# A change to a kernel

A Trainium2 kernel in Tile. Each change is traced through the code before it is run; then its result is given, and at the end why.

## The inputs

From the reference program:

~~~python
D_MODEL = 2048
BATCH = 1
SEQ = 512
DEPTH = 1
EPS = 1e-6
D_MIX = 2 * D_MODEL
CONV_K = 4
CHUNK = 128
SSD_WIDTH = D_MIX // 2
SSD_HEAD_DIM = 64
SSD_HEADS = SSD_WIDTH // SSD_HEAD_DIM
SSD_GROUPS = 8
SSD_STATE = 128
SSD_XBC = SSD_WIDTH + 2 * SSD_GROUPS * SSD_STATE
LRU_WIDTH = D_MIX // 4
LRU_BLOCKS = 16
LRU_BLOCK = LRU_WIDTH // LRU_BLOCKS
LRU_C = 8.0
MLSTM_WIDTH = D_MIX // 4
MLSTM_HEADS = 4
MLSTM_HEAD_DIM = MLSTM_WIDTH // MLSTM_HEADS
MLSTM_QKV_BLOCK = 4
MLSTM_NBLK = MLSTM_WIDTH // MLSTM_QKV_BLOCK
MLSTM_KSCALE = MLSTM_HEAD_DIM ** -0.5
D_FF = ((8 * D_MODEL + 3 * 256 - 1) // (3 * 256)) * 256
IN_SIZES = (SSD_WIDTH, SSD_XBC, SSD_HEADS, LRU_WIDTH, LRU_WIDTH, MLSTM_WIDTH, MLSTM_WIDTH)
D_IN = sum(IN_SIZES)
IN_SPLITS = [sum(IN_SIZES[:i + 1]) for i in range(len(IN_SIZES) - 1)]
kernel_name = "hymba_ssd_rglru_mlstm_hybrid"
_first_inputs = setup_inputs
_narrow_inputs = setup_inputs
~~~

The reference program's inputs, by name, type and shape:

~~~text
x: float32 [1, 512, 2048]
norm1_w: float32 [1, 2048]
w_in: float32 [1, 2048, 10272]
ssd_conv_w: float32 [1, 4, 4096]
ssd_conv_b: float32 [1, 4096]
ssd_dt_bias: float32 [1, 32]
ssd_a_log: float32 [1, 32]
ssd_d: float32 [1, 32]
ssd_norm_w: float32 [1, 2048]
lru_conv_w: float32 [1, 4, 1024]
lru_conv_b: float32 [1, 1024]
lru_w_a: float32 [1, 16, 64, 64]
lru_b_a: float32 [1, 1024]
lru_w_x: float32 [1, 16, 64, 64]
lru_b_x: float32 [1, 1024]
lru_lambda: float32 [1, 1024]
ml_conv_w: float32 [1, 4, 1024]
ml_conv_b: float32 [1, 1024]
ml_w_q: float32 [1, 256, 4, 4]
ml_w_k: float32 [1, 256, 4, 4]
ml_w_v: float32 [1, 256, 4, 4]
ml_w_if: float32 [1, 3072, 8]
ml_b_if: float32 [1, 8]
ml_norm_w: float32 [1, 1024]
w_out: float32 [1, 4096, 2048]
norm2_w: float32 [1, 2048]
w_gate_up: float32 [1, 2048, 11264]
w_down: float32 [1, 5632, 2048]
norm_f_w: float32 [2048]
~~~

## The kernel

This version passes the check below. Parts that the changes do not touch are left out, as marked.

~~~python
from contextlib import ExitStack
import numpy as np
import concourse.bass as bass
import concourse.tile as tile
from concourse import mybir
F32 = mybir.dt.float32
F32R = mybir.dt.float32r
AF = mybir.ActivationFunctionType
ALU = mybir.AluOpType
PSUM = bass.MemoryType.PSUM
DRAM = bass.MemoryType.DRAM
P = 128
T = 512
NCH = 4
KD = 16
NF = 44
FB = 4
NB = NF // FB
NG = 8
EPS = 1e-6
BIG = 3.0e38
GELU_C = 0.7978845608028654
V_N1, V_N2, V_NF = 0, 16, 32
V_SCW, V_SCB = 48, 176
V_LCW, V_LCB = 208, 240
V_MCW, V_MCB = 248, 280
V_SN, V_D = 288, 304
V_BA, V_BX, V_LAM, V_MN = 320, 328, 336, 344
NV = 352
LRU_AT = (0, 0, 1, 2, 4, 6)
YA_EARLY = 16
def unit_order():
    o = []
    for g in range(NG):
        o += [("B", g), ("C", g), ("X", 2 * g), ("X", 2 * g + 1), ("Z", 2 * g), ("Z", 2 * g + 1)]
    lru = [[("LG", i), ("LX", i)] for i in range(8)]
    o += sum(lru[:LRU_AT[0]], []) + [("MX", i) for i in range(8)] + sum(lru[LRU_AT[0]:LRU_AT[1]], [])
    for h in range(4):
        o += [("MO", 2 * h), ("MO", 2 * h + 1)] + sum(lru[LRU_AT[1 + h]:LRU_AT[2 + h]], [])
    return o + sum(lru[LRU_AT[5]:], [])
FIRST = dict(Z=0, X=2048, B=4096, C=5120, LG=6176, LX=7200, MX=8224, MO=9248)
C_DT = 6144
UNITS = unit_order()
def trunk(tc, A, out):
    nc = tc.nc
    sync, act, dve, pool, pe = nc.sync, nc.scalar, nc.vector, nc.gpsimd, nc.tensor
    ctx = ExitStack()
    const = ctx.enter_context(tc.tile_pool(name="const", bufs=1))
    wpool = ctx.enter_context(tc.tile_pool(name="wpool", bufs=1))
    dram = ctx.enter_context(tc.tile_pool(name="dram", bufs=1, space=DRAM))
    ps_mm = ctx.enter_context(tc.tile_pool(name="ps_mm", bufs=3, space=PSUM))
    ps_sm = ctx.enter_context(tc.tile_pool(name="ps_sm", bufs=5, space=PSUM))
    def bank(name):
        return ps_sm.tile([P, T], F32, name=name, tag="sm")
    def tt(eng, o, a, b, op):
        eng.tensor_tensor(out=o, in0=a, in1=b, op=op)
    def stt(o, a, s, b, op0, op1):
        dve.scalar_tensor_tensor(out=o, in0=a, scalar=s, in1=b, op0=op0, op1=op1)
    def actf(o, a, f, **kw):
        act.activation(out=o, in_=a, func=f, **kw)
    vecs = const.tile([P, NV], F32, name="vecs")
    sync.dma_start(out=vecs, in_=A["vecs"])
    rows = const.tile([36, 4], F32, name="rows")
    cmat = const.tile([P, 2 * P + 36 + 32], F32, name="cmat")
    ident, negmask, sel, sel32 = cmat[:, 0:P], cmat[:, P:2 * P], cmat[:, 2 * P:2 * P + 36], cmat[:, 2 * P + 36:]
    ones = const.tile([P, P], F32, name="ones")
    pool.memset(ones, 1.0)
    one4 = const.tile([P, P], F32, name="one4")
# ... lines 69 to 71 left out
    eps = const.tile([P, 1], F32, name="eps")
    pool.memset(eps, EPS)
    half = const.tile([P, NV], F32, name="half")
    def vc(i, n=1):
        return vecs[:, i:i + n]
    def hv(i, n=1):
        return half[:, i:i + n]
    loaded = {}
    def load(src, h, ahead=False):
        early = isinstance(src, int)
        if early and not ahead and (src, h) in loaded:
            return loaded.pop((src, h))
        r = wpool.tile([P, 8 * P], F32, name="raw", tag="raw", bufs=3)
        s = A["w_in"][src] if early else src
        sync.dma_start(out=r, in_=s[:, h * 8 * P:(h + 1) * 8 * P])
        if ahead:
            loaded[src, h] = r
        return r
    def weights(src):
        parts = []
        for h in range(2):
            r = load(src, h)
            hi = wpool.tile([P, 8 * P], F32R, name="whi", tag="whi", bufs=3)
            lo = wpool.tile([P, 8 * P], F32R, name="wlo", tag="wlo", bufs=3)
            actf(hi, r, AF.Copy)
            tt(dve, lo, r, hi.bitcast(F32), ALU.subtract)
            parts.append((hi, lo))
        return [tuple(x[:, k % 8 * P:(k % 8 + 1) * P] for x in parts[k // 8]) for k in range(16)]
    def product(ps, w, xs, cols=slice(0, T)):
        n = len(w)
        for k in range(n):
            (wh, wl), (xh, xl) = w[k], xs[k]
            pe.matmul(ps, lhsT=wh, rhs=xh[:, cols], start=k == 0, stop=False)
            pe.matmul(ps, lhsT=wh, rhs=xl[:, cols], start=False, stop=False)
            pe.matmul(ps, lhsT=wl, rhs=xh[:, cols], start=False, stop=k == n - 1)
    def unit(src, xs):
        ps = ps_mm.tile([P, T], F32, name="mm", tag="mm")
        product(ps, weights(src), xs)
        return ps
    def split_scaled(pl, x, w, tag):
        hi = pl.tile([P, T], F32R, name=tag + "h", tag=tag + "h")
        lo = pl.tile([P, T], F32R, name=tag + "l", tag=tag + "l")
        actf(hi, x, AF.Copy, scale=w)
        stt(lo, x, w, hi.bitcast(F32), ALU.mult, ALU.subtract)
        return hi, lo
    def split(pl, x, tag):
        hi = pl.tile([P, T], F32R, name=tag + "h", tag=tag + "h")
        lo = pl.tile([P, T], F32R, name=tag + "l", tag=tag + "l")
        actf(hi, x, AF.Copy)
        tt(dve, lo, x, hi.bitcast(F32), ALU.subtract)
        return hi, lo
    def mean_rsqrt(ps, n, pl, tag):
        r = pl.tile([P, n], F32, name=tag, tag=tag)
        actf(r, ps[:, 0:n], AF.Sqrt, scale=1.0 / (KD * P), bias=eps)
        dve.reciprocal(out=r, in_=r)
        return r
    def chunk_cumsum(o, x, n):
        for c in range(NCH):
            s = slice(c * P, (c + 1) * P)
            dve.tensor_tensor_scan(out=o[:, s], data0=ones[0:n, :], data1=x[:, s], initial=0.0,
                                   op0=ALU.mult, op1=ALU.add)
    def log1p_exp_neg(e, n, w, pl, **kw):
        r = pl.tile([n, w], F32, name="l1_r", **kw)
        p = pl.tile([n, w], F32, name="l1_p", **kw)
        r2 = pl.tile([n, w], F32, name="l1_r2", **kw)
        dve.tensor_scalar(out=p, in0=e, scalar1=2.0, scalar2=None, op0=ALU.add)
        dve.reciprocal(out=r, in_=p)
# ... lines 139 to 146 left out
    upool_cm = tc.tile_pool(name="upool", bufs=16, reuse_waits="tile")
    upool = upool_cm.__enter__()
    mix_cm = tc.tile_pool(name="mix", bufs=2, reuse_waits="tile")
    mix = mix_cm.__enter__()
    u = []
    with tc.tile_pool(name="start", bufs=1, side="right", reuse_waits="tile") as st:
        wdt = st.tile([P, KD, 32], F32, name="wdt")
# ... lines 154 to 156 left out
        for q in range(4):
            xq = st.tile([P, 4, T], F32, name=f"xq{q}")
# ... lines 159 to 169 left out
            for k in range(4 * q, 4 * q + 4):
                hi = upool.tile([P, T], F32R, name="uh", tag="uh")
                lo = upool.tile([P, T], F32R, name="ul", tag="ul")
                if k % 2:
                    pool.tensor_scalar(out=hi, in0=xq[:, k % 4], scalar1=vc(V_N1 + k), scalar2=None, op0=ALU.mult)
                else:
                    actf(hi, xq[:, k % 4], AF.Copy, scale=vc(V_N1 + k))
                stt(lo, xq[:, k % 4], vc(V_N1 + k), hi.bitcast(F32), ALU.mult, ALU.subtract)
                u.append((hi, lo))
            sq = st.tile([P, 4, T], F32, name="sqq", tag="sqq", bufs=2)
            actf(sq, xq, AF.Square)
            for j in range(4):
                pe.matmul(ps_q[32 * j:32 * j + 32, :], lhsT=ones[:, 0:32], rhs=sq[:, j], start=q == 0, stop=q == 3)
        part = st.tile([P, T], F32, name="part", tag="part", bufs=2)
        actf(part, ps_q, AF.Copy)
        ps = bank("ps_rs")
        pe.matmul(ps, lhsT=one4, rhs=part, start=True, stop=True)
        rsb = mean_rsqrt(ps, T, const, "rsb")
        part = st.tile([P, T], F32, name="part", tag="part", bufs=2)
        actf(part, ps_t, AF.Copy)
        ps_t = bank("ps_t2")
        pe.matmul(ps_t[0:32, :], lhsT=sel32, rhs=part, start=True, stop=True)
    dve.tensor_scalar(out=half, in0=vecs, scalar1=0.5, scalar2=None, op0=ALU.mult)
    index = {n: i for i, n in enumerate(UNITS)}
    def project(kind, i):
        return unit(index[kind, i], u)
    def conv(ps, w, b, tile_i, ntiles, silu, dst):
        cin, o = dst
# ... lines 198 to 200 left out
        a = mix.tile([P, T], F32, name="cacc", tag="cacc") if silu else o
# ... lines 202 to 204 left out
        if silu:
            t = mix.tile([P, T], F32, name="ct", tag="t0")
# ... lines 207 to 209 left out
    def new_cin():
        return mix.tile([P, T + 3], F32, name="cin", tag="cin")
    y_dram = [dram.tile([P, T], F32, name=f"y{i}") for i in range(32)]
    stat_d = dram.tile([NG, T], F32, name="stat_d")
    with tc.tile_pool(name="ssd", bufs=2, side="right", reuse_waits="tile") as sp:
        dx = sp.tile([32, T], F32, name="dx", tag="csb", bufs=7)
        dl = sp.tile([32, T], F32, name="dl", tag="csb", bufs=7)
# ... lines 217 to 222 left out
        an = const.tile([32, 1], F32, name="an")
# ... lines 224 to 226 left out
        cs = sp.tile([32, T], F32, name="cs", tag="csb", bufs=7)
        chunk_cumsum(cs, dx, 32)
        cend = const.tile([32, NCH], F32, name="cend")
        dve.tensor_copy(cend, cs[:, P - 1::P])
        cs_d = dram.tile([32, T], F32, name="cs_d")
        cend_d = dram.tile([32, NCH], F32, name="cend_d")
        sync.dma_start(out=cs_d, in_=cs)
        sync.dma_start(out=cend_d, in_=cend)
        ps = bank("ps_tok")
        for i, src in enumerate((dl, cs)):
# ... lines 237 to 239 left out
        tok = sp.tile([P, 2, NCH, 32], F32, name="tok", bufs=1)
        dve.tensor_copy(tok.rearrange("p a c h -> p (a c h)"), ps[:, 0:256])
        dt_tok, cs_tok = tok[:, 0], tok[:, 1]
        cend_b = sp.tile([P, 32, NCH], F32, name="cend_b", bufs=1)
        sync.dma_start(out=cend_b.rearrange("p h c -> p (h c)"),
                       in_=cend_d.rearrange("h c -> (h c)").unsqueeze(0).to_broadcast([P, 32 * NCH]))
        wtok = sp.tile([P, NCH, 32], F32, name="wtok", bufs=1)
# ... lines 247 to 249 left out
        dec = sp.tile([P, NCH, 32], F32, name="dec", bufs=1)
        actf(dec, cend_b.rearrange("p h c -> p c h"), AF.Exp)
        for g in range(NG):
            bT = conv(project("B", g), V_SCW, V_SCB, 16 + g, 32, True, (new_cin(), sp.tile([P, T], F32, name="bT")))
            cT = conv(project("C", g), V_SCW, V_SCB, 24 + g, 32, True, (new_cin(), sp.tile([P, T], F32, name="cT")))
            xsT = [conv(project("X", 2 * g + j), V_SCW, V_SCB, 2 * g + j, 32, True,
                        (new_cin(), sp.tile([P, T], F32, name="xsT", tag="xsT", bufs=3))) for j in range(2)]
            zs = []
            for j in range(2):
                ps = project("Z", 2 * g + j)
                zh = mix.tile([P, T], F32, name="zh", tag="cacc")
                tt(dve, zh, ps, rsb, ALU.mult)
                z = sp.tile([P, T], F32, name="zs", tag="zs", bufs=3)
# ... lines 263 to 268 left out
            btok = sp.tile([P, NCH, P], F32, name="btok", bufs=1)
# ... lines 270 to 274 left out
            sc = sp.tile([P, T], F32, name="sc", bufs=1)
            actf(sc, ps_s, AF.Copy)
            gsum = None
            for j in range(2):
# ... lines 279 to 282 left out
                xd = sp.tile([P, NCH, P], F32, name="xd")
                xw = sp.tile([P, NCH - 1, P], F32, name="xw")
# ... lines 285 to 292 left out
                hs = sp.tile([P, NCH - 1, P], F32, name="hs", bufs=1)
# ... lines 294 to 299 left out
                ecs = sp.tile([P, T], F32, name="ecs")
                ps_d = bank("ps_d")
                es = []
                for i in range(2):
                    h = h0 + i
                    e = sp.tile([P, T], F32, name="csb", tag="csb", bufs=7)
# ... lines 306 to 322 left out
                y = sp.tile([P, T], F32, name="y")
# ... lines 324 to 328 left out
                sq = sp.tile([P, T], F32, name="gsq")
# ... lines 330 to 338 left out
            gs = sp.tile([P, P], F32, name="gs", bufs=1)
            actf(gs, ps[:, 0:P], AF.Copy)
            sync.dma_start(out=stat_d[g].rearrange("(c t) -> c t", c=NCH), in_=gs[0:P:32, :])
        gst = const.tile([P, 32], F32, name="gst")
        sync.dma_start(out=gst, in_=stat_d.rearrange("g (a b) -> (g a) b", b=32))
        actf(gst, gst, AF.Sqrt, scale=1.0 / 256, bias=eps)
        dve.reciprocal(out=gst, in_=gst)
        grs_d = dram.tile([NG, T], F32, name="grs_d")
        sync.dma_start(out=grs_d.rearrange("g (a b) -> (g a) b", b=32), in_=gst)
    sp2 = const.tile([P, 2, 8], F32, name="sp2")
    se = const.tile([P, 8], F32, name="se")
# ... lines 350 to 356 left out
    def lru(i):
        ps = project("LG", i)
        ge = mix.tile([P, T], F32, name="ge")
        gv = mix.tile([P, T], F32, name="gv", tag="cacc")
        tt(dve, ge, ps, rsb, ALU.mult)
        actf(gv, ge, AF.Square)
        dve.tensor_scalar(out=gv, in0=gv, scalar1=0.044715, scalar2=1.0, op0=ALU.mult, op1=ALU.add)
        tt(pool, gv, gv, ge, ALU.mult)
        actf(gv, gv, AF.Tanh, scale=GELU_C)
        stt(ge, gv, 1.0, ge, ALU.add, ALU.mult)
        xc = mix.tile([P, T], F32, name="xc", bufs=1)
        conv(project("LX", i), V_LCW, V_LCB, i, 8, False, (new_cin(), xc))
        lbd = mix.tile([P, 2, P], F32, name="lbd", bufs=1)
        sync.dma_start(out=lbd.rearrange("p a b -> p (a b)"), in_=A["lru_bd"][i])
        tr = mix.tile([P, T], F32, name="tr", bufs=1)
        ti = mix.tile([P, T], F32, name="ti", bufs=1)
        for k, (o, b) in enumerate(((tr, V_BA), (ti, V_BX))):
            ps = bank("ps_l")
            pe.matmul(ps, lhsT=lbd[:, k, :], rhs=xc, start=True, stop=True)
            actf(o, ps, AF.Sigmoid, bias=vc(b + i))
        tt(dve, xc, xc, ti, ALU.mult)
        th, q = ti, tr
        a = mix.tile([P, T], F32, name="la", tag="t0")
        m = mix.tile([P, T], F32, name="lm", tag="cacc")
        actf(a, tr, AF.Exp, scale=sp2[:, 1, i:i + 1])
        actf(th, tr, AF.Tanh, scale=sp2[:, 0, i:i + 1])
        actf(q, a, AF.Identity, bias=ones[:, 0:1])
        tt(dve, m, th, q, ALU.mult)
        stt(m, a, -1.0, m, ALU.add, ALU.add)
        tt(dve, m, m, q, ALU.mult)
        stt(a, m, -0.5, a, ALU.mult, ALU.add)
        actf(th, th, AF.Sqrt)
        stt(q, a, 1.0, th, ALU.add, ALU.mult)
        tt(pool, xc, xc, q, ALU.mult)
        hh = mix.tile([P, T], F32, name="hh", tag="cacc")
        dve.tensor_tensor_scan(out=hh, data0=a, data1=xc, initial=0.0, op0=ALU.mult, op1=ALU.add)
        stt(ge, hh, 0.5, ge, ALU.mult, ALU.mult)
        sync.dma_start(out=y_dram[16 + i], in_=ge)
    for i in range(LRU_AT[0]):
        lru(i)
    with tc.tile_pool(name="ml", bufs=1, side="right", reuse_waits="tile") as mp:
        mx, mc = [], []
        for i in range(8):
            cin = mp.tile([P, T + 3], F32, name=f"mx{i}")
            o = mp.tile([P, T], F32, name=f"mc{i}")
# ... lines 402 to 406 left out
        wif = mp.tile([P, 3, 8, 4, 8], F32, name="wif", tag="va")
        sync.dma_start(out=wif.rearrange("p a b c d -> p (a b c d)"), in_=A["w_if"])
        w4 = mp.tile([P, 5, 8, 4], F32, name="w4")
# ... lines 410 to 413 left out
        weff = mp.tile([P, 2, 8, 32], F32, name="weff", tag="tot")
# ... lines 415 to 418 left out
        ps = bank("ps_ga")
# ... lines 420 to 424 left out
        gsum = mp.tile([P, T], F32, name="gsum", tag="w", bufs=9)
        actf(gsum, ps, AF.Copy)
        ps = bank("ps_gs")
        pe.matmul(ps[0:36, :], lhsT=sel, rhs=gsum, start=True, stop=True)
        def row(n):
            return mp.tile([4, T], F32, name=n, tag="w", bufs=9)
        ig, lf, t1 = row("ig"), row("lf"), row("t1")
# ... lines 432 to 439 left out
        G = [row(n) for n in ("a_r", "si_r", "em_r", "pw_r")]
        a_r, si_r, em_r, pw_r = G
        tt(dve, a_r, ig, bc, ALU.subtract)
        R = lp
        m = mp.tile([4, NCH], F32, name="m")
# ... lines 445 to 455 left out
        actf(si_r, si_r, AF.Exp, scale=-1.0)
        actf(em_r, em_r, AF.Exp, scale=-1.0)
        actf(pw_r, pw_r, AF.Exp)
        R_d = dram.tile([4, T], F32, name="R_d")
        sync.dma_start(out=R_d, in_=R)
        so = mp.tile([4, NCH], F32, name="so")
        dve.tensor_copy(so, si_r[:, P - 1::P])
        so_d = dram.tile([4, NCH], F32, name="so_d")
        sync.dma_start(out=so_d, in_=so)
        sold = mp.tile([P, 4 * NCH], F32, name="sold")
        sync.dma_start(out=sold, in_=so_d.rearrange("h c -> (h c)").unsqueeze(0).to_broadcast([P, 4 * NCH]))
        ps = bank("ps_gt")
# ... lines 468 to 471 left out
        gt = mp.tile([P, 4, NCH, 4], F32, name="gt")
        dve.tensor_copy(gt.rearrange("p k c h -> p (k c h)"), ps[:, 0:64])
        for h in range(4):
            gates = []
            for e in range(2):
                og = mp.tile([P, T], F32, name="og", tag="og", bufs=2)
# ... lines 478 to 481 left out
            bdv = mp.tile([P, 2, P], F32, name="bdv")
            sync.dma_start(out=bdv.rearrange("p a b -> p (a b)"), in_=A["ml_bdv"][h])
            Rb = mp.tile([P, T], F32, name="Rb", tag="w", bufs=9)
            sync.dma_start(out=Rb, in_=R_d[h:h + 1, :].to_broadcast([P, T]))
            qT, kT, kt = [], [], []
            for e in range(2):
                i = 2 * h + e
                q = mp.tile([P, T], F32, name="qT", tag="w", bufs=9)
                k = mp.tile([P, T], F32, name="kT", tag="w", bufs=9)
                for j in range(4):
                    mcj = mc[i]
                    if j:
                        mcj = mp.tile([P, T], F32, name="mcj", tag="mcj", bufs=3)
# ... lines 495 to 506 left out
                kk = mp.tile([P, NCH - 1, P], F32, name="kt", tag="w", bufs=9)
# ... lines 508 to 511 left out
            va = mp.tile([P, NCH, 258], F32, name="va")
# ... lines 513 to 532 left out
            tot = mp.tile([P, NCH, 258], F32, name="tot")
            st = None
            for c in range(NCH):
# ... lines 536 to 546 left out
                if c < NCH - 1:
                    vw = mp.tile([P, 258], F32, name="vw", tag="vw", bufs=1)
                    pool.tensor_scalar(out=vw, in0=va[:, c, :], scalar1=gt[:, 3, c, h:h + 1], scalar2=None, op0=ALU.mult)
                    new = []
                    for e in range(2):
                        ps = bank("ps_c")
                        pe.matmul(ps[:, 0:258], lhsT=kt[e][:, c, :], rhs=vw, start=True, stop=True)
                        cn = mp.tile([P, 258], F32, name="cn", tag="cn", bufs=4)
# ... lines 555 to 561 left out
            d1 = mp.tile([P, NCH], F32, name="d1", tag="d1", bufs=2)
            stt(d1, den, -1.0, den, ALU.mult, ALU.max)
            tt(dve, d1, d1, gt[:, 2, :, h], ALU.max)
            ri = mp.tile([P, NCH], F32, name="ri", tag="ri", bufs=2)
            dve.reciprocal(out=ri, in_=d1)
            mv = mp.tile([P, NCH, 2], F32, name="mv", tag="mv", bufs=2)
            for c in range(NCH):
                bst = mp.tile([P, 6], F32, name="bst", tag="bst", bufs=2)
                dve.bn_stats(out=bst, in_=tot[:, c, 0:256])
                dve.bn_aggr(out=mv[:, c, :], in_=bst)
            sd = mp.tile([P, NCH], F32, name="sd", tag="sd", bufs=2)
# ... lines 573 to 580 left out
            for e in range(2):
                i = 2 * h + e
                og = gates[e]
                ps = bank("ps_ht")
                for c in range(NCH):
                    pe.transpose(out=ps[:, c * P:(c + 1) * P], in_=tot[:, c, e * P:(e + 1) * P], identity=ident)
                stt(og, ps, hv(V_MN + i), og, ALU.mult, ALU.mult)
                sync.dma_start(out=y_dram[24 + i], in_=og)
            for i in range(LRU_AT[1 + h], LRU_AT[2 + h]):
                lru(i)
    h_d = [dram.tile([P, T], F32, name=f"h{i}") for i in range(KD)]
    vpool_cm = tc.tile_pool(name="vpool", bufs=16, side="right", reuse_waits="tile")
    vpool = vpool_cm.__enter__()
    ya = []
    def ssd_half(k):
        if k % 2 == 0:
            gb.append(vpool.tile([P, T], F32, name="gb", bufs=2))
            sync.dma_start(out=gb[-1], in_=grs_d[k // 2:k // 2 + 1, :].to_broadcast([P, T]))
        yt = vpool.tile([P, T], F32, name="yt", bufs=3)
        sync.dma_start(out=yt, in_=y_dram[k])
        stt(yt, yt, hv(V_SN + k), gb[-1], ALU.mult, ALU.mult)
        ya.append(split(vpool, yt, "v"))
    gb = []
    for k in range(YA_EARLY):
        ssd_half(k)
    for i in range(LRU_AT[5], 8):
        lru(i)
    mix_cm.__exit__(None, None, None)
    for k in range(YA_EARLY, KD):
        ssd_half(k)
    with tc.tile_pool(name="wo", bufs=2, reuse_waits="tile") as wo:
        for m in range(KD):
            xt = vpool.tile([P, T], F32, name="hx", tag="yt", bufs=3)
            sync.dma_start(out=xt, in_=A["xT"][m // 4, :, m % 4 * T:(m % 4 + 1) * T])
            ps = unit(A["w_out"][0, m], ya)
            tt(dve, xt, ps, xt, ALU.add)
            sync.dma_start(out=h_d[m], in_=xt)
        yb = []
        for k in range(KD):
            yt = wo.tile([P, T], F32, name="yt")
            sync.dma_start(out=yt, in_=y_dram[16 + k])
            yb.append(split(upool, yt, "u"))
        u2 = []
        acc = wo.tile([P, T], F32, name="acc", bufs=1)
        for m in range(KD):
            xt = wo.tile([P, T], F32, name="hx", tag="hx")
            sync.dma_start(out=xt, in_=h_d[m])
            ps = unit(A["w_out"][1, m], yb)
            ht = wo.tile([P, T], F32, name="ht", tag="ht")
            tt(dve, ht, ps, xt, ALU.add)
            sync.dma_start(out=h_d[m], in_=ht)
            u2.append(split_scaled(vpool, ht, vc(V_N2 + m), "v"))
            if m == 0:
                tt(pool, acc, ht, ht, ALU.mult)
            else:
                sq = wo.tile([P, T], F32, name="hsq", tag="hsq")
                actf(sq, ht, AF.Square)
                tt(pool, acc, acc, sq, ALU.add)
        ps = bank("ps_rs")
        pe.matmul(ps, lhsT=ones, rhs=acc, start=True, stop=True)
        rsb = mean_rsqrt(ps, T, const, "rsb")
    upool_cm.__exit__(None, None, None)
    with tc.tile_pool(name="ff", bufs=2, reuse_waits="tile") as ff:
        rsh = ff.tile([P, T], F32, name="rsh", bufs=1)
        dve.tensor_scalar(out=rsh, in0=rsb, scalar1=0.5, scalar2=None, op0=ALU.mult)
        h = []
        for q in range(8):
            ht = ff.tile([P, 2, T], F32, name=f"hf{q}", bufs=1)
            for j in range(2):
                sync.dma_start(out=ht[:, j], in_=h_d[2 * q + j])
            h.append(ht)
        def gate_up(b):
            acts = []
            for f in range(FB * b, FB * b + FB):
                gt_ = ff.tile([P, T], F32, name="fg")
                tt(dve, gt_, unit(A["w_gu"][f, 0], u2), rsh, ALU.mult)
                t = ff.tile([P, T], F32, name="ft")
                actf(t, gt_, AF.Tanh)
                stt(gt_, t, 1.0, gt_, ALU.add, ALU.mult)
                up = ff.tile([P, T], F32, name="fu")
                tt(dve, up, unit(A["w_gu"][f, 1], u2), rsb, ALU.mult)
                tt(dve, up, up, gt_, ALU.mult)
                hi = ff.tile([P, T], F32R, name="ah", bufs=10)
                lo = ff.tile([P, T], F32R, name="al", bufs=10)
                actf(hi, up, AF.Copy)
                tt(dve, lo, up, hi.bitcast(F32), ALU.subtract)
                acts.append((hi, lo))
            return acts
        def down(b, acts, cols=slice(0, T), done=None):
            n = cols.stop - cols.start
            for mg in range(4):
                w = weights(A["w_down"][b, mg])
                for m in range(4 * mg, 4 * mg + 4):
                    ps = ps_mm.tile([P, T], F32, name="mm", tag="mm")
                    product(ps[:, 0:n], w[4 * (m % 4):4 * (m % 4) + 4], acts, cols)
                    hm = h[m // 2][:, m % 2, cols]
                    tt(dve, hm, hm, ps[:, 0:n], ALU.add)
                    if done:
                        done(m, hm)
        prev = None
        for b in range(NB):
            cur = gate_up(b)
            if prev is not None:
                down(b - 1, prev)
            prev = cur
        HT = T // 2
        first, second = slice(0, HT), slice(HT, T)
        def on_pool(m, cols):
            return m % 3 != 0 if cols is first else m % 3 == 2
        def squares(acc, late, m, hm, cols):
            if m == 0:
                actf(acc, hm, AF.Square)
            else:
                sq = ff.tile([P, HT], F32, name="fsq", tag="ft" if m < KD - 2 else f"fl{m}")
                if m < KD - 1:
                    actf(sq, hm, AF.Square)
                else:
                    tt(dve, sq, hm, hm, ALU.mult)
                if m < KD - 2:
                    tt(pool if m < 13 else dve, acc, acc, sq, ALU.add)
                else:
                    late.append(sq)
            if on_pool(m, cols):
                actf(hm, hm, AF.Copy, scale=vc(V_NF + m))
        def token_scale(acc, late):
            ps = bank("ps_rs")
            pe.matmul(ps[:, 0:HT], lhsT=ones, rhs=acc, start=True, stop=False)
            for sq in late:
                pe.matmul(ps[:, 0:HT], lhsT=ones, rhs=sq, start=False, stop=sq is late[-1])
            return mean_rsqrt(ps, HT, ff, "fu")
        def store(q, rsf, cols):
            for j in range(2):
                m, hm = 2 * q + j, h[q][:, j, cols]
                if on_pool(m, cols):
                    tt(pool, hm, hm, rsf, ALU.mult)
                else:
                    stt(hm, hm, vc(V_NF + m), rsf, ALU.mult, ALU.mult)
            sync.dma_start(out=out[2 * q:2 * q + 2, :, cols].rearrange("m p t -> p m t"), in_=h[q][:, :, cols])
        acc1 = ff.tile([P, HT], F32, name="facc", tag="fg")
        acc2 = ff.tile([P, HT], F32, name="facc", tag="fg")
        late1, late2 = [], []
        def first_done(m, hm):
            squares(acc1, late1, m, hm, first)
        down(NB - 1, prev, first, first_done)
        rsf = []
        def second_done(m, hm):
            if m == 2:
                rsf.append(token_scale(acc1, late1))
            if 4 <= m < 12:
                store(m - 4, rsf[0], first)
            squares(acc2, late2, m, hm, second)
        down(NB - 1, prev, second, second_done)
        r = token_scale(acc2, late2)
        for q in range(8):
            store(q, r, second)
    vpool_cm.__exit__(None, None, None)
    ctx.close()
def tiles_of(w):
    n_p, n_m = w.shape[0] // P, w.shape[1] // P
    return np.ascontiguousarray(w.reshape(n_p, P, n_m, P).transpose(2, 1, 0, 3).reshape(n_m, P, n_p * P))
def columns(v):
    return np.asarray(v).reshape(-1, P).T
def blocks(w, n):
    c = w.shape[1]
    per = P // c
    o = np.zeros((w.shape[0] // per, P, P), w.dtype)
    for i in range(per):
        o[:, i * c:(i + 1) * c, i * c:(i + 1) * c] = w[i::per]
    assert o.shape[0] == n
    return o
def pack(x, norm1_w, w_in, ssd_conv_w, ssd_conv_b, ssd_dt_bias, ssd_a_log, ssd_d, ssd_norm_w,
         lru_conv_w, lru_conv_b, lru_w_a, lru_b_a, lru_w_x, lru_b_x, lru_lambda,
         ml_conv_w, ml_conv_b, ml_w_q, ml_w_k, ml_w_v, ml_w_if, ml_b_if, ml_norm_w,
         w_out, norm2_w, w_gate_up, w_down, norm_f_w):
    a = {}
    a["xT"] = np.ascontiguousarray(x[0].T.reshape(4, 4, P, T).transpose(0, 2, 1, 3)).reshape(4, P, 4 * T)
    w = w_in[0]
    a["w_in"] = tiles_of(np.concatenate([w[:, FIRST[n] + P * i:FIRST[n] + P * (i + 1)] for n, i in UNITS], axis=1))
    a["w_dt"] = np.ascontiguousarray(w[:, C_DT:C_DT + 32].reshape(KD, P, 32).transpose(1, 0, 2)).reshape(P, KD * 32)
    a["w_out"] = np.stack([tiles_of(w_out[0][s:s + 2048]) for s in (0, 2048)])
    gu = tiles_of(w_gate_up[0])
    a["w_gu"] = np.ascontiguousarray(np.stack([gu[:NF], gu[NF:]], axis=1))
    d = w_down[0].reshape(NB, FB, P, 4, 4, P)
    a["w_down"] = np.ascontiguousarray(d.transpose(0, 3, 2, 4, 1, 5)).reshape(NB, 4, P, 16 * P)
    vec = [columns(norm1_w[0]), columns(norm2_w[0]), columns(norm_f_w)]
    vec += [columns(ssd_conv_w[0][j]) for j in range(4)] + [columns(ssd_conv_b[0])]
    vec += [columns(lru_conv_w[0][j]) for j in range(4)] + [columns(lru_conv_b[0])]
    vec += [columns(ml_conv_w[0][j]) for j in range(4)] + [columns(ml_conv_b[0])]
    vec += [columns(ssd_norm_w[0]), columns(np.repeat(ssd_d[0], 64))]
    vec += [columns(v[0]) for v in (lru_b_a, lru_b_x, lru_lambda, ml_norm_w)]
    a["vecs"] = np.ascontiguousarray(np.concatenate(vec, axis=1))
    rows = np.zeros((36, 4), np.float32)
    rows[0:32, 0] = ssd_dt_bias[0]
    rows[0:32, 1] = ssd_a_log[0]
# ... lines 775 to 781 left out
    a["cmat"] = np.concatenate([np.eye(P), tri, sel, np.tile(np.eye(32), (4, 1))], axis=1).astype(np.float32)
# ... lines 783 to 789 left out
    wi = ml_w_if[0].reshape(3, 8, 32, 4, 8).repeat(4, axis=2)
    a["w_if"] = np.ascontiguousarray(wi.transpose(2, 0, 1, 3, 4)).reshape(P, 768)
    return a
def kernel(**inputs):
    import concourse.bacc as bacc
    from concourse.bass_utils import run_bass_kernel_spmd as run
    a = pack(**{k: np.asarray(v) for k, v in inputs.items()})
    nc = bacc.Bacc("TRN2", target_bir_lowering=False, num_devices=1)
    A = {n: nc.dram_tensor("in_" + n, v.shape, mybir.dt.from_np(v.dtype), kind="ExternalInput").ap()
         for n, v in a.items()}
    out = nc.dram_tensor("out_0_dram", (KD, P, T), F32, kind="ExternalOutput").ap()
    with tile.TileContext(nc, schedule_with_timeline_sim=True) as tc:
        trunk(tc, A, out)
    r = run(nc, [{"in_" + n: v for n, v in a.items()}], core_ids=[0])
    return np.ascontiguousarray(r.results[0]["out_0_dram"].reshape(KD * P, T).T)[None]
~~~

## The check

Each version is built for the chip and then run in the instruction-level simulator with its race detector on. The run must end, and the outputs must be finite and agree with the reference within bounds. A version can fail by a data race, a semaphore race, a deadlock, NaN or inf, wrong values, a read of memory that it has not written, or a refusal by the build. The simulator fills memory that was never written with NaN and refuses most reads of bytes that still belong to an earlier tile. Tile gives a tile its slot at its first write; tiles of one tag take their slots in the order in which the code first writes them, while other ready work may be reordered; a deadlock over slots is found when the kernel is built. The race detector takes semaphore waits and drains, with what follows from them, as order. Queue order serves between TensorE's matmuls and transposes, except in the row-tile case below; on another engine it does not order a compute instruction's write after an earlier compute instruction's read, whatever the distance. It also counts as data races, when nothing orders them, two engines on one PSUM bank and 32-partition quadrant, reads included; two matmuls from different row tiles of one tiling mode into one bank and quadrant; and two Pool instructions in which different Q7 cores both read or both write the same 16 partitions, the cores being counted from each operand's start partition. A wait on an engine's compute instruction covers its earlier compute instructions. Most reads of SBUF or PSUM bytes last written under another tensor's name are refused, padding included.

## Change 1, to the kernel above

~~~diff
--- before.py
+++ after.py
@@ -48,8 +48,10 @@
     const = ctx.enter_context(tc.tile_pool(name="const", bufs=1))
     wpool = ctx.enter_context(tc.tile_pool(name="wpool", bufs=1))
     dram = ctx.enter_context(tc.tile_pool(name="dram", bufs=1, space=DRAM))
-    ps_mm = ctx.enter_context(tc.tile_pool(name="ps_mm", bufs=3, space=PSUM))
-    ps_sm = ctx.enter_context(tc.tile_pool(name="ps_sm", bufs=5, space=PSUM))
+    ps_mm_cm = tc.tile_pool(name="ps_mm", bufs=3, space=PSUM)
+    ps_mm = ps_mm_cm.__enter__()
+    ps_sm_cm = tc.tile_pool(name="ps_sm", bufs=5, space=PSUM)
+    ps_sm = ps_sm_cm.__enter__()
     def bank(name):
         return ps_sm.tile([P, T], F32, name=name, tag="sm")
     def tt(eng, o, a, b, op):
@@ -121,7 +123,7 @@
         tt(dve, lo, x, hi.bitcast(F32), ALU.subtract)
         return hi, lo
     def mean_rsqrt(ps, n, pl, tag):
-        r = pl.tile([P, n], F32, name=tag, tag=tag)
+        r = pl.tile([P, n], F32, name=tag, tag=tag, bufs=1)
         actf(r, ps[:, 0:n], AF.Sqrt, scale=1.0 / (KD * P), bias=eps)
         dve.reciprocal(out=r, in_=r)
         return r
@@ -184,7 +186,7 @@
         actf(part, ps_q, AF.Copy)
         ps = bank("ps_rs")
         pe.matmul(ps, lhsT=one4, rhs=part, start=True, stop=True)
-        rsb = mean_rsqrt(ps, T, const, "rsb")
+        rsb = mean_rsqrt(ps, T, upool, "rsb")
         part = st.tile([P, T], F32, name="part", tag="part", bufs=2)
         actf(part, ps_t, AF.Copy)
         ps_t = bank("ps_t2")
@@ -588,19 +590,27 @@
                 sync.dma_start(out=y_dram[24 + i], in_=og)
             for i in range(LRU_AT[1 + h], LRU_AT[2 + h]):
                 lru(i)
-    h_d = [dram.tile([P, T], F32, name=f"h{i}") for i in range(KD)]
-    vpool_cm = tc.tile_pool(name="vpool", bufs=16, side="right", reuse_waits="tile")
+    h_d = [dram.tile([P, KD * P], F32, name=f"h{t}") for t in range(4)]
+    vpool_cm = tc.tile_pool(name="vpool", bufs=32, side="right", reuse_waits="tile")
     vpool = vpool_cm.__enter__()
-    ya = []
+    def vtile(dt, name):
+        return vpool.tile([P, T], dt, name=name, tag="v")
+    def split_into(x, make):
+        hi, lo = make(F32R, "vh"), make(F32R, "vl")
+        actf(hi, x, AF.Copy)
+        tt(dve, lo, x, hi.bitcast(F32), ALU.subtract)
+        return hi, lo
+    ga_cm = tc.tile_pool(name="ga", bufs=2, side="right", reuse_waits="tile")
+    ga = ga_cm.__enter__()
+    ya, gb = [], []
     def ssd_half(k):
         if k % 2 == 0:
-            gb.append(vpool.tile([P, T], F32, name="gb", bufs=2))
+            gb.append(ga.tile([P, T], F32, name="gb"))
             sync.dma_start(out=gb[-1], in_=grs_d[k // 2:k // 2 + 1, :].to_broadcast([P, T]))
-        yt = vpool.tile([P, T], F32, name="yt", bufs=3)
+        yt = ga.tile([P, T], F32, name="yt", bufs=3)
         sync.dma_start(out=yt, in_=y_dram[k])
         stt(yt, yt, hv(V_SN + k), gb[-1], ALU.mult, ALU.mult)
-        ya.append(split(vpool, yt, "v"))
-    gb = []
+        ya.append(split_into(yt, vtile))
     for k in range(YA_EARLY):
         ssd_half(k)
     for i in range(LRU_AT[5], 8):
@@ -608,136 +618,229 @@
     mix_cm.__exit__(None, None, None)
     for k in range(YA_EARLY, KD):
         ssd_half(k)
+    ga_cm.__exit__(None, None, None)
+    ps_sm_cm.__exit__(None, None, None)
+    ps_mm_cm.__exit__(None, None, None)
+    ps_ac = ctx.enter_context(tc.tile_pool(name="ps_ac", bufs=6, space=PSUM))
+    ps_tp = ctx.enter_context(tc.tile_pool(name="ps_tp", bufs=2, space=PSUM))
+    def acc_bank():
+        return ps_ac.tile([P, T], F32, name="ac", tag="ac")
+    def raw_tile(src):
+        r = wpool.tile([P, 2 * T], F32, name="raw", tag="raw", bufs=3)
+        sync.dma_start(out=r, in_=src)
+        return r
+    def halves(r):
+        hi = wpool.tile([P, 2 * T], F32R, name="whi", tag="whi", bufs=3)
+        lo = wpool.tile([P, 2 * T], F32R, name="wlo", tag="wlo", bufs=3)
+        actf(hi, r, AF.Copy)
+        tt(dve, lo, r, hi.bitcast(F32), ALU.subtract)
+        return [(hi[:, j * T:(j + 1) * T], lo[:, j * T:(j + 1) * T]) for j in range(2)]
+    def three(ps, x, w, first, last):
+        (xh, xl), (wh, wl) = x, w
+        pe.matmul(ps, lhsT=xh, rhs=wh, start=first, stop=False)
+        pe.matmul(ps, lhsT=xh, rhs=wl, start=False, stop=False)
+        pe.matmul(ps, lhsT=xl, rhs=wh, start=False, stop=last)
+    def all_tokens(srcs, x):
+        ps = [acc_bank() for _ in range(4)]
+        for n, src in enumerate(srcs):
+            w = halves(raw_tile(src))
+            for j in range(2):
+                for t in range(4):
+                    three(ps[t], x(2 * n + j, t), w[j], n + j == 0, n == len(srcs) - 1 and j == 1)
+        return ps
+    def token_tile(xs):
+        return lambda k, t: tuple(v[:, t * P:(t + 1) * P] for v in xs[k])
     with tc.tile_pool(name="wo", bufs=2, reuse_waits="tile") as wo:
-        for m in range(KD):
-            xt = vpool.tile([P, T], F32, name="hx", tag="yt", bufs=3)
-            sync.dma_start(out=xt, in_=A["xT"][m // 4, :, m % 4 * T:(m % 4 + 1) * T])
-            ps = unit(A["w_out"][0, m], ya)
-            tt(dve, xt, ps, xt, ALU.add)
-            sync.dma_start(out=h_d[m], in_=xt)
+        for mb in range(4):
+            cols = slice(mb * T, (mb + 1) * T)
+            ps = all_tokens([A["w_out"][0, mb, n] for n in range(8)], token_tile(ya))
+            for t in range(4):
+                xt = wo.tile([P, T], F32, name="hx", tag="hx", bufs=4)
+                sync.dma_start(out=xt, in_=A["x"][t, :, cols])
+                tt(dve, xt, ps[t], xt, ALU.add)
+                sync.dma_start(out=h_d[t][:, cols], in_=xt)
         yb = []
         for k in range(KD):
             yt = wo.tile([P, T], F32, name="yt")
             sync.dma_start(out=yt, in_=y_dram[16 + k])
             yb.append(split(upool, yt, "u"))
-        u2 = []
-        acc = wo.tile([P, T], F32, name="acc", bufs=1)
-        for m in range(KD):
-            xt = wo.tile([P, T], F32, name="hx", tag="hx")
-            sync.dma_start(out=xt, in_=h_d[m])
-            ps = unit(A["w_out"][1, m], yb)
-            ht = wo.tile([P, T], F32, name="ht", tag="ht")
-            tt(dve, ht, ps, xt, ALU.add)
-            sync.dma_start(out=h_d[m], in_=ht)
-            u2.append(split_scaled(vpool, ht, vc(V_N2 + m), "v"))
-            if m == 0:
-                tt(pool, acc, ht, ht, ALU.mult)
-            else:
-                sq = wo.tile([P, T], F32, name="hsq", tag="hsq")
-                actf(sq, ht, AF.Square)
-                tt(pool, acc, acc, sq, ALU.add)
-        ps = bank("ps_rs")
-        pe.matmul(ps, lhsT=ones, rhs=acc, start=True, stop=True)
-        rsb = mean_rsqrt(ps, T, const, "rsb")
+        ft = {}
+        xs = {}
+        stats = const.tile([P, 4, 4, 6], F32, name="stats")
+        def put(i, q, a, x, make):
+            xs[i, q, a] = split_into(x, make)
+        for mb in range(4):
+            cols = slice(mb * T, (mb + 1) * T)
+            ps = all_tokens([A["w_out"][1, mb, n] for n in range(8)], token_tile(yb))
+            for t in range(4):
+                xt = wo.tile([P, T], F32, name="hx", tag="hx", bufs=4)
+                sync.dma_start(out=xt, in_=h_d[t][:, cols])
+                tt(dve, xt, ps[t], xt, ALU.add)
+                sync.dma_start(out=h_d[t][:, cols], in_=xt)
+                dve.bn_stats(out=stats[:, t, mb], in_=xt)
+                tp = ps_tp.tile([P, T], F32, name="tp", tag="tp")
+                for d in range(4):
+                    pe.transpose(out=tp[:, d * P:(d + 1) * P], in_=xt[:, d * P:(d + 1) * P], identity=ident)
+                f = vtile(F32, "ft")
+                tt(dve, f.rearrange("p (d t) -> p d t", d=4), tp.rearrange("p (d t) -> p d t", d=4),
+                   vc(V_N2 + 4 * mb, 4).unsqueeze(2).to_broadcast([P, 4, P]), ALU.mult)
+                ft[t, mb] = f
+            if mb < 2:
+                for a in range(2):
+                    put(1, mb, a, ft[a, mb], vtile)
+                    s3 = wo.tile([P, T], F32, name="s3")
+                    tt(dve, s3, ft[a, mb], ft[a + 2, mb], ALU.subtract)
+                    put(7, mb, a, s3, vtile)
     upool_cm.__exit__(None, None, None)
-    with tc.tile_pool(name="ff", bufs=2, reuse_waits="tile") as ff:
-        rsh = ff.tile([P, T], F32, name="rsh", bufs=1)
-        dve.tensor_scalar(out=rsh, in0=rsb, scalar1=0.5, scalar2=None, op0=ALU.mult)
+    xpool_cm = tc.tile_pool(name="xpool", bufs=25, reuse_waits="tile")
+    xpool = xpool_cm.__enter__()
+    def xtile(dt, name):
+        return xpool.tile([P, T], dt, name=name, tag="x")
+    for i in (5, 6, 3):
+        for q in range(2):
+            for a in range(2):
+                f11, f12, f21, f22 = ft[a, q], ft[a, q + 2], ft[a + 2, q], ft[a + 2, q + 2]
+                if i == 5:
+                    tt(dve, f21, f21, f22, ALU.add)
+                    put(5, q, a, f21, xtile)
+                elif i == 6:
+                    tt(dve, f11, f21, f11, ALU.subtract)
+                    put(6, q, a, f11, xtile)
+                else:
+                    tt(dve, f11, f12, f11, ALU.subtract)
+                    put(3, q, a, f11, xtile)
+    for i, n in ((2, 0), (4, 2)):
+        for q in range(2):
+            for a in range(2):
+                put(i, q, a, ft[a + n, q + 2], vtile if i == 2 else (vtile if (q, a) != (1, 1) else xtile))
+    mv = const.tile([P, 4, 2], F32, name="mv")
+    for t in range(4):
+        dve.bn_aggr(out=mv[:, t, :], in_=stats[:, t].rearrange("p a b -> p (a b)"))
+    def rms(mv, n, name):
+        r = const.tile([P, n], F32, name=name)
+        tt(dve, r, mv[:, :, 0], mv[:, :, 0], ALU.mult)
+        tt(dve, r, r, mv[:, :, 1], ALU.add)
+        actf(r, r, AF.Sqrt, bias=eps)
+        dve.reciprocal(out=r, in_=r)
+        return r
+    rs = rms(mv, 4, "rs")
+    rsh = const.tile([P, 4], F32, name="rsh")
+    dve.tensor_scalar(out=rsh, in0=rs, scalar1=0.5, scalar2=None, op0=ALU.mult)
+    rs2 = const.tile([P, 4], F32, name="rs2")
+    tt(dve, rs2, rs, rsh, ALU.mult)
+    at_d = [dram.tile([4, P, T], F32, name=f"at{j}") for j in range(NB)]
+    with tc.tile_pool(name="gu", bufs=2, reuse_waits="tile") as gu:
+        def wk(src, tag):
+            r = gu.tile([P, 2 * T], F32, name=tag, tag=tag, bufs=4)
+            sync.dma_start(out=r, in_=src)
+            return r
+        def seven(j):
+            def src(quad, n):
+                return A["w_gu"][j, quad, n]
+            def block(i, ps, tiles, first=True, last=True):
+                for n in range(4):
+                    w = halves(tiles(n))
+                    for k in range(2):
+                        for a in range(2):
+                            d = 2 * (n % 2) + k
+                            x = tuple(v[:, d * P:(d + 1) * P] for v in xs[i, n // 2, a])
+                            three(ps[a], x, w[k], first and n + k == 0, last and n == 3 and k == 1)
+            def save(ps, name):
+                o = [gu.tile([P, T], F32, name=name, tag=name) for _ in range(2)]
+                for a in range(2):
+                    actf(o[a], ps[a], AF.Copy)
+                return o
+            def swiglu(t, g, u):
+                e = gu.tile([P, T], F32, name="e", tag="e", bufs=3)
+                actf(e, g, AF.Tanh, scale=rsh[:, t:t + 1])
+                stt(e, e, 1.0, g, ALU.add, ALU.mult)
+                stt(u, e, rs2[:, t:t + 1], u, ALU.mult, ALU.mult)
+                tp = ps_tp.tile([P, T], F32, name="tp", tag="tp")
+                for f in range(4):
+                    pe.transpose(out=tp[:, f * P:(f + 1) * P], in_=u[:, f * P:(f + 1) * P], identity=ident)
+                e = gu.tile([P, T], F32, name="e", tag="e", bufs=3)
+                actf(e, tp, AF.Copy)
+                sync.dma_start(out=at_d[j][t], in_=e)
+            b1, b2, b3 = ([acc_bank() for _ in range(2)] for _ in range(3))
+            s = [wk(src(0, n), "k1") for n in range(4)]
+            block(1, b1, lambda n: s[n], last=False)
+            r1 = save(b1, "r1")
+            def t1(n):
+                w = raw_tile(src(1, n))
+                tt(dve, s[n], w, s[n], ALU.subtract)
+                return s[n]
+            block(5, b2, t1, last=False)
+            r5 = save(b2, "r5")
+            v = [wk(src(3, n), "k2") for n in range(4)]
+            def t2(n):
+                tt(dve, s[n], v[n], s[n], ALU.subtract)
+                return s[n]
+            block(6, b1, t2, first=False, last=False)
+            r2 = save(b1, "r2")
+            block(3, b2, lambda n: v[n], first=False)
+            for a in range(2):
+                tt(dve, r2[a], r2[a], b2[a], ALU.add)
+            def t3(n):
+                w = raw_tile(src(1, n))
+                tt(dve, w, v[n], w, ALU.subtract)
+                return w
+            block(7, b1, t3, first=False, last=False)
+            for a in range(2):
+                tt(dve, r5[a], r5[a], b1[a], ALU.add)
+            v2 = [wk(src(2, n), "k2") for n in range(4)]
+            block(2, b3, lambda n: v2[n])
+            for a in range(2):
+                tt(dve, r1[a], r1[a], b3[a], ALU.add)
+                swiglu(a, r1[a], r2[a])
+            def t4(n):
+                tt(dve, v2[n], v2[n], s[n], ALU.subtract)
+                return v2[n]
+            block(4, b1, t4, first=False)
+            for a in range(2):
+                swiglu(a + 2, b1[a], r5[a])
+        for j in range(NB):
+            seven(j)
+    xpool_cm.__exit__(None, None, None)
+    vpool_cm.__exit__(None, None, None)
+    with tc.tile_pool(name="dn", bufs=1, reuse_waits="tile") as dn:
         h = []
-        for q in range(8):
-            ht = ff.tile([P, 2, T], F32, name=f"hf{q}", bufs=1)
-            for j in range(2):
-                sync.dma_start(out=ht[:, j], in_=h_d[2 * q + j])
+        for t in range(4):
+            ht = dn.tile([P, KD * P], F32, name=f"hf{t}")
+            sync.dma_start(out=ht, in_=h_d[t])
             h.append(ht)
-        def gate_up(b):
-            acts = []
-            for f in range(FB * b, FB * b + FB):
-                gt_ = ff.tile([P, T], F32, name="fg")
-                tt(dve, gt_, unit(A["w_gu"][f, 0], u2), rsh, ALU.mult)
-                t = ff.tile([P, T], F32, name="ft")
-                actf(t, gt_, AF.Tanh)
-                stt(gt_, t, 1.0, gt_, ALU.add, ALU.mult)
-                up = ff.tile([P, T], F32, name="fu")
-                tt(dve, up, unit(A["w_gu"][f, 1], u2), rsb, ALU.mult)
-                tt(dve, up, up, gt_, ALU.mult)
-                hi = ff.tile([P, T], F32R, name="ah", bufs=10)
-                lo = ff.tile([P, T], F32R, name="al", bufs=10)
-                actf(hi, up, AF.Copy)
-                tt(dve, lo, up, hi.bitcast(F32), ALU.subtract)
-                acts.append((hi, lo))
-            return acts
-        def down(b, acts, cols=slice(0, T), done=None):
-            n = cols.stop - cols.start
-            for mg in range(4):
-                w = weights(A["w_down"][b, mg])
-                for m in range(4 * mg, 4 * mg + 4):
-                    ps = ps_mm.tile([P, T], F32, name="mm", tag="mm")
-                    product(ps[:, 0:n], w[4 * (m % 4):4 * (m % 4) + 4], acts, cols)
-                    hm = h[m // 2][:, m % 2, cols]
-                    tt(dve, hm, hm, ps[:, 0:n], ALU.add)
-                    if done:
-                        done(m, hm)
-        prev = None
-        for b in range(NB):
-            cur = gate_up(b)
-            if prev is not None:
-                down(b - 1, prev)
-            prev = cur
-        HT = T // 2
-        first, second = slice(0, HT), slice(HT, T)
-        def on_pool(m, cols):
-            return m % 3 != 0 if cols is first else m % 3 == 2
-        def squares(acc, late, m, hm, cols):
-            if m == 0:
-                actf(acc, hm, AF.Square)
-            else:
-                sq = ff.tile([P, HT], F32, name="fsq", tag="ft" if m < KD - 2 else f"fl{m}")
-                if m < KD - 1:
-                    actf(sq, hm, AF.Square)
-                else:
-                    tt(dve, sq, hm, hm, ALU.mult)
-                if m < KD - 2:
-                    tt(pool if m < 13 else dve, acc, acc, sq, ALU.add)
-                else:
-                    late.append(sq)
-            if on_pool(m, cols):
-                actf(hm, hm, AF.Copy, scale=vc(V_NF + m))
-        def token_scale(acc, late):
-            ps = bank("ps_rs")
-            pe.matmul(ps[:, 0:HT], lhsT=ones, rhs=acc, start=True, stop=False)
-            for sq in late:
-                pe.matmul(ps[:, 0:HT], lhsT=ones, rhs=sq, start=False, stop=sq is late[-1])
-            return mean_rsqrt(ps, HT, ff, "fu")
-        def store(q, rsf, cols):
-            for j in range(2):
-                m, hm = 2 * q + j, h[q][:, j, cols]
-                if on_pool(m, cols):
-                    tt(pool, hm, hm, rsf, ALU.mult)
-                else:
-                    stt(hm, hm, vc(V_NF + m), rsf, ALU.mult, ALU.mult)
-            sync.dma_start(out=out[2 * q:2 * q + 2, :, cols].rearrange("m p t -> p m t"), in_=h[q][:, :, cols])
-        acc1 = ff.tile([P, HT], F32, name="facc", tag="fg")
-        acc2 = ff.tile([P, HT], F32, name="facc", tag="fg")
-        late1, late2 = [], []
-        def first_done(m, hm):
-            squares(acc1, late1, m, hm, first)
-        down(NB - 1, prev, first, first_done)
-        rsf = []
-        def second_done(m, hm):
-            if m == 2:
-                rsf.append(token_scale(acc1, late1))
-            if 4 <= m < 12:
-                store(m - 4, rsf[0], first)
-            squares(acc2, late2, m, hm, second)
-        down(NB - 1, prev, second, second_done)
-        r = token_scale(acc2, late2)
-        for q in range(8):
-            store(q, r, second)
-    vpool_cm.__exit__(None, None, None)
+        nf = dn.tile([P, KD * P], F32, name="nf")
+        sync.dma_start(out=nf, in_=A["norm_f"].to_broadcast([P, KD * P]))
+        stats = dn.tile([P, 4, 4, 6], F32, name="stats")
+        for js in (range(0, 6), range(6, NB)):
+            acts = {}
+            for j in js:
+                for t in range(4):
+                    e = dn.tile([P, T], F32, name="ae", bufs=3)
+                    sync.dma_start(out=e, in_=at_d[j][t])
+                    acts[j, t] = split_into(e, lambda dt, name: dn.tile([P, T], dt, name=name, tag="a", bufs=54))
+            def act_of(k, t):
+                f = k % 4
+                return tuple(v[:, f * P:(f + 1) * P] for v in acts[js[0] + k // 4, t])
+            for mb in range(4):
+                cols = slice(mb * T, (mb + 1) * T)
+                ps = all_tokens([A["w_down"][mb, n] for n in range(2 * js[0], 2 * js[-1] + 2)], act_of)
+                for t in range(4):
+                    tt(dve, h[t][:, cols], h[t][:, cols], ps[t], ALU.add)
+                    if js[-1] == NB - 1:
+                        dve.bn_stats(out=stats[:, t, mb], in_=h[t][:, cols])
+        for t in range(4):
+            mv = dn.tile([P, 1, 2], F32, name=f"mv{t}")
+            dve.bn_aggr(out=mv[:, 0], in_=stats[:, t].rearrange("p a b -> p (a b)"))
+            r = rms(mv, 1, f"rf{t}")
+            stt(h[t], h[t], r, nf, ALU.mult, ALU.mult)
+            sync.dma_start(out=out[t], in_=h[t])
     ctx.close()
 def tiles_of(w):
     n_p, n_m = w.shape[0] // P, w.shape[1] // P
     return np.ascontiguousarray(w.reshape(n_p, P, n_m, P).transpose(2, 1, 0, 3).reshape(n_m, P, n_p * P))
+def moving(w):
+    n_k, n_m = w.shape[0] // (2 * P), w.shape[1] // T
+    return np.ascontiguousarray(w.reshape(n_k, 2, P, n_m, T).transpose(3, 0, 2, 1, 4)).reshape(n_m, n_k, P, 2 * T)
 def columns(v):
     return np.asarray(v).reshape(-1, P).T
 def blocks(w, n):
@@ -757,11 +860,12 @@
     w = w_in[0]
     a["w_in"] = tiles_of(np.concatenate([w[:, FIRST[n] + P * i:FIRST[n] + P * (i + 1)] for n, i in UNITS], axis=1))
     a["w_dt"] = np.ascontiguousarray(w[:, C_DT:C_DT + 32].reshape(KD, P, 32).transpose(1, 0, 2)).reshape(P, KD * 32)
-    a["w_out"] = np.stack([tiles_of(w_out[0][s:s + 2048]) for s in (0, 2048)])
-    gu = tiles_of(w_gate_up[0])
-    a["w_gu"] = np.ascontiguousarray(np.stack([gu[:NF], gu[NF:]], axis=1))
-    d = w_down[0].reshape(NB, FB, P, 4, 4, P)
-    a["w_down"] = np.ascontiguousarray(d.transpose(0, 3, 2, 4, 1, 5)).reshape(NB, 4, P, 16 * P)
+    a["x"] = np.ascontiguousarray(x[0]).reshape(4, P, KD * P)
+    a["norm_f"] = np.ascontiguousarray(norm_f_w).reshape(1, KD * P)
+    a["w_out"] = moving(w_out[0]).reshape(4, 2, 8, P, 2 * T).transpose(1, 0, 2, 3, 4)
+    a["w_gu"] = moving(w_gate_up[0]).reshape(2, NB, 2, 4, P, 2 * T).transpose(1, 2, 0, 3, 4, 5).reshape(NB, 4, 4, P, 2 * T)
+    a["w_down"] = moving(w_down[0])
+    a = {n: np.ascontiguousarray(v) for n, v in a.items()}
     vec = [columns(norm1_w[0]), columns(norm2_w[0]), columns(norm_f_w)]
     vec += [columns(ssd_conv_w[0][j]) for j in range(4)] + [columns(ssd_conv_b[0])]
     vec += [columns(lru_conv_w[0][j]) for j in range(4)] + [columns(lru_conv_b[0])]
@@ -797,8 +901,8 @@
     nc = bacc.Bacc("TRN2", target_bir_lowering=False, num_devices=1)
     A = {n: nc.dram_tensor("in_" + n, v.shape, mybir.dt.from_np(v.dtype), kind="ExternalInput").ap()
          for n, v in a.items()}
-    out = nc.dram_tensor("out_0_dram", (KD, P, T), F32, kind="ExternalOutput").ap()
+    out = nc.dram_tensor("out_0_dram", (4, P, KD * P), F32, kind="ExternalOutput").ap()
     with tile.TileContext(nc, schedule_with_timeline_sim=True) as tc:
         trunk(tc, A, out)
     r = run(nc, [{"in_" + n: v for n, v in a.items()}], core_ids=[0])
-    return np.ascontiguousarray(r.results[0]["out_0_dram"].reshape(KD * P, T).T)[None]
+    return r.results[0]["out_0_dram"].reshape(1, T, KD * P)
~~~

### Trace

1. Hunks in order.
 - `ps_mm` (3 banks) and `ps_sm` (5 banks) become hand-closed pools.
 - `mean_rsqrt` gets `bufs=1`, and `rsb` moves from `const` to `upool`.
 - `h_d` becomes four token-major DRAM tiles. `vpool` now has 32 slots under one tag "v". `ga` holds `gb`/`yt`.
 - The PSUM pools are replaced by `ps_ac` (6) and `ps_tp` (2). New helpers include `raw_tile`, `halves`, `three` and `all_tokens`.
 - The `wo` phase is rewritten: bn_stats, transposes, `ft`, `xs[1]`, `xs[7]`.
 - `xpool` (25 slots, tag "x") takes operands 5, 6 and 3 and put (1,1) of operand 4; `rms`, `at_d` and `gu` with `seven` follow.
 - `dn` does the down product and final norm. `pack` and the output layout change.

2. PSUM. The old pools close before `ps_ac` opens, and 6 + 2 = 8 banks of 2 KiB. Is `bank()` called later? No: after `ps_sm_cm.__exit__` only `acc_bank` and `ps_tp.tile` occur. `rsb` is read by conv, `dx`, lru and the Z and MO units, all before `upool_cm.__exit__`. That closes both.

3. Weight layouts. `moving(w_out)` has n_k=16, n_m=4, reshaped to (4,2,8,P,1024) and transposed to (2,4,8,...), so `A["w_out"][1, mb, n]` starts at row 2048. D_FF is 5632, so `w_gate_up` gives n_m=22, n_k=8. The reshape (2,11,2,4,...) with transpose (1,2,0,...) makes quad = 2*khalf + (gate or up): 0=B11, 1=B12, 2=B21, 3=B22. For `w_down`, n_k=22: the first group reads n=0..11, the second 12..21. `act_of(k)` picks block `js[0]+k//4`, column block k%4, the same rows. Indices agree.

4. Does the seven-product algebra hold? Operand 5 is A21+A22=S1, operand 6 is S1-A11=S2, operand 3 is A12-S2=S4, and operand 7 is A11-A21=S3. Weights: t1 = B12-B11, t2 = B22-T1, t3 = B22-B12, t4 = B21-T2. Then `r1` = P1+P2 is the gate for tokens 0,1. `r2` = P1+P6+P5+P3 is its up part. `r5` = P5+P1+P6+P7 is the up part for tokens 2,3. `b1` finally adds P7 and A22(B21-T2), the gate for tokens 2,3. `rs2` = 0.5·rs² supplies both scales. The algebra is right.

5. Accumulation flags. `save(b1, "r1")` reads a group with stop=False, and block 6 continues with first=False. The Trainium skill's PSUM page allows a synchronised read of a partial sum inside an accumulation group. No other group uses start in that bank meanwhile, because each of the six `acc_bank` tiles has its own bank. On the chip the sum survives.

6. Engine legality. `tt(dve, f..., tp..., vc(...)...)` has one PSUM input. `stt(e, e, 1.0, g)` with g=`b1[a]` also has one. Pool work does not touch PSUM. The 512-column outputs fill one bank. `rms` computes mean²+var from four groups of 512 elements; `stats` is written for every mb before `bn_aggr`. Nothing is refused here by these engine rules.

7. Slots of tag "v". `ya` uses 16·2 = 32, last read in the first `w_out` pass. The second pass writes `ft[t, mb]`: 4·4 = 16 tiles. For mb=0 and mb=1, `put(1,...)` and `put(7,...)` write 2·2 tiles each per mb, which makes 16. At mb=3 this is 16+16 = 32 of 32, exactly full and still satisfiable.

8. Slots of tag "x". The loop `for i in (5, 6, 3)` makes 2·2 puts per i, each calling `make` twice: 8 tiles per i, 24 in all. Their in-place arithmetic ends the life of the four `f11` and four `f21` tiles, returning 8 "v" slots.

9. The last loop. For i=2, four puts take 8 "v" slots and release the four `f12` tiles, leaving 4 free. For i=4, (0,0) takes 2 and returns 1, leaving 3; (0,1) leaves 2; (1,0) leaves 1. Put (1,1) goes to `xtile`: `vtile if (q, a) != (1, 1) else xtile`. It makes two "x" tiles, numbers 25 and 26. The pool is `bufs=25`.

10. Can any of the first 25 be released for number 26? They are `xs[5]`, `xs[6]`, `xs[3]` and the hi half of `xs[4,1,1]`. Each is read by `block(i, ...)` in every `seven(j)`, j=0..10, so a release needs the reads of j=10. Tile 26 is the lo half of `xs[4,1,1]`, read by `block(4, b1, t4, first=False)` at j=0 for a=1, n=2,3.

11. Could the scheduler run the later j first and free a slot? Without that block, b1 of j=0 cannot finish, so it keeps two of six banks. The four others serve b1 and b2 of j=1; b3 of j=1 needs two more and finds none. `v2` of j=0 also keeps "k2" slots, which v of j=1 needs. So the reads of j=10 are unreachable. The wait is a cycle: tile 26 waits for j=10, j=10 waits for block 4 of j=0, and that block waits for tile 26.

12. Does space refuse the build before this? In the `gu` phase: `xpool` 25·2048 = 51200, `vpool` 65536, `wpool` 36864, `gu` 16384+16384+12288+6144 = 51200; sum 204800. Visible `const` tiles padded to 32 bytes: vecs 1408, rows 32, cmat 1296, ones and one4 1024, eps 32, half 1408, an and cend 64, gst 128, sp2 and se 96, stats 384, mv 32, rs/rsh/rs2 96, rf0..3 128; sum 6128. Total 210928, against about 208 KiB by the skill's SBUF page. It fits by about 1,900 bytes, as far as printed lines show.

13. Other phases. At the late lru with `ga` open: upool 67584, visible mix 23616, vpool 65536, ga 10240, wpool 36864, const 6128, total 209968, which fits. `dn`: tag "a" needs 6·4·2 = 48 of 54 slots, then 40; its space is 32768+8192+384+6144+110592 plus small tiles, well inside with wpool. The `ssd` and `ml` totals cannot be formed because lines are left out; `const` loses 2048 bytes and gains 640 while `upool` gains 2048, so growth there is small.

14. Remaining places. "k1" and "k2" hold four tiles, each set dead before the next set is first written. "e" has 3 slots, and each swiglu drops the first e before the second is needed. `raw` is read by `halves` straight after loading. None of these blocks.

15. Weighing. The arithmetic, layouts and banks hold. The "x" pool holds 25 tiles where 26 are live together until the final block, on every schedule. The forecast is a slot deadlock found when the kernel is built. A space refusal from unseen lines is the minor alternative.

Verdict before the run: it deadlocks (chance of passing: 3 in 100).

### Result

The version deadlocked.

~~~text
DeadlockException: Deadlock detected!
Tile vl_10790 (needed by I-10792, InstTensorTensor from kernel.py::58) is waiting for a slot of tag 'x' of pool 'xpool' (bufs=25); all of that tag's slots are held by vh_10702, vh_10707, vh_10712, vh_10717, vh_10722, vh_10727, vh_10732, vh_10737, vh_10742, vh_10747, vh_10752, vh_10757, vh_10789, vl_10703, vl_10708, vl_10713, vl_10718, vl_10723, vl_10728, vl_10733, vl_10738, vl_10743, vl_10748, vl_10753, vl_10758.
Tile k1_11979 (needed by I-11980, InstDMACopy from kernel.py::735) is waiting for a slot of tag 'k1' (without tag= or offset=, a tile's tag is its name) of pool 'gu' (bufs=4); all of that tag's slots are held by k1_11403, k1_11405, k1_11407, k1_11409.
Tile raw_11762 (needed by I-11763, InstDMACopy from kernel.py::630) is waiting for a slot of tag 'raw' (without tag= or offset=, a tile's tag is its name) of pool 'wpool' (bufs=3); all of that tag's slots are held by raw_11705, raw_11724, raw_11743.
Tile r5_11556 (needed by I-11558, InstActivation from kernel.py::62) is waiting for a slot of tag 'r5' (without tag= or offset=, a tile's tag is its name) of pool 'gu' (bufs=2); all of that tag's slots are held by r5_10980, r5_11555.
Tile whi_11655 (needed by I-11657, InstActivation from kernel.py::62) is waiting for a slot of tag 'whi' (without tag= or offset=, a tile's tag is its name) of pool 'wpool' (bufs=3); all of that tag's slots are held by whi_11340, whi_11357, whi_11639.
Tile k2_11785 (needed by I-11786, InstDMACopy from kernel.py::735) is waiting for a slot of tag 'k2' (without tag= or offset=, a tile's tag is its name) of pool 'gu' (bufs=4); all of that tag's slots are held by k2_11561, k2_11563, k2_11565, k2_11783.
If the tiles on a line above must be live at the same time, raise bufs= for their tag or give some of them another tag.
  line 905, in kernel: with tile.TileContext(nc, schedule_with_timeline_sim=True) as tc:
~~~

## Why change 1 failed

Another version passed the same check. Against the failing version (the hunks that bear on the fault; 4 others are left out):

~~~diff
--- before.py
+++ after.py
@@ -712,7 +712,8 @@
     for i, n in ((2, 0), (4, 2)):
         for q in range(2):
             for a in range(2):
-                put(i, q, a, ft[a + n, q + 2], vtile if i == 2 else (vtile if (q, a) != (1, 1) else xtile))
+                whole = (i, q, a) != (4, 1, 1)
+                put(i, q, a, ft[a + n, q + 2], lambda dt, n, w=whole: (vtile if w or n == "vl" else xtile)(dt, n))
     mv = const.tile([P, 4, 2], F32, name="mv")
     for t in range(4):
         dve.bn_aggr(out=mv[:, t, :], in_=stats[:, t].rearrange("p a b -> p (a b)"))
~~~

The rule comes from the message and the settled account of Tile: a tile needs a free slot of its tag at its first write. `xpool` has `bufs=25`. The loop `for i in (5, 6, 3)` makes 3·2·2 puts of two tiles, which is 24 "x" tiles. The last put, (4, 1, 1), sends both halves to `xtile`. Its `vh_10789` takes slot 25 and its `vl_10790` is number 26. The message lists 13 `vh` and 12 `vl` holders, 25 in all.

All 25 are read by `block(i, ...)` in every `seven(j)`, so none is released before j=10. At j=0, `block(4, b1, t4, first=False)` needs the waiting lo half for a=1, n=2,3. That keeps `r5[1]`, likely `r5_10980`, so `r5_11556` cannot be saved and later j cannot finish. The `k1`, `k2`, `raw` and `whi` lines likely follow from this.

The repair's `vtile if w or n == "vl" else xtile` moves the lo half to tag "v". There 24 slots are held before i=2. The four i=2 puts make it 28 and three i=4 puts make it 31, so one is free. This is a cure: 25 of 25 and 32 of 32. The four hunks left out are marked as not bearing on the fault; the failing version with this hunk alone is not run.

On a chip. The build stops while the instructions are being ordered, so no program exists and nothing reaches a chip.

The trace in hindsight. The forecast was right; steps 8 to 10 decided it.
- Step 11: "keeps two of six banks" is false. Only a=1 reads the missing tile, so `b1[0]` can finish, and `r5_11555` already has a slot.
- Step 11: "b3 of j=1 needs two more and finds none" is false. `b2` is read out before `b3` is first written; the `r5` tag is what blocks.
- Step 11: "`v2` of j=0 also keeps "k2" slots" is false. `halves` has copied them; the holders likely belong to j=1.
- Step 12: "sum 6128" is false. `cmat` pads to 1312, so the sum is 6144, the total 210944 and the margin about 1,900.
- Step 13: "total 209968" should be 209984.
- Step 14: "`raw` is read by `halves` straight after loading" is not true of every load. In `t1` only the subtraction reads the raw tile, and in `t3` a subtraction rewrites it before `halves` reads it.

No space refusal came first. Step 13 left the `ssd` and `ml` totals to unseen lines.

To carry over. When a change parks long-lived hi/lo pairs under one tag in a pool of fixed size, count two tiles per put against `bufs`, and check whether any holder is released before the last tile's first reader.
